# A change to a kernel

A Trainium2 kernel in Tile. Each change is traced through the code before it is run; then its result is given, and at the end why.

## The inputs

From the reference program:

~~~python
D_MODEL = 2048
BATCH = 1
SEQ = 256
DEPTH = 2
HEAD_DIM = 64
N_MIX_HEADS = D_MODEL // HEAD_DIM
A_HEADS = N_MIX_HEADS // 4
A_KV_HEADS = A_HEADS // 4
B_HEADS = N_MIX_HEADS // 4
C_HEADS = N_MIX_HEADS - A_HEADS - B_HEADS
C_KV_HEADS = C_HEADS // 4
A_W = A_HEADS * HEAD_DIM
A_KV_W = A_KV_HEADS * HEAD_DIM
B_W = B_HEADS * HEAD_DIM
C_W = C_HEADS * HEAD_DIM
C_KV_W = C_KV_HEADS * HEAD_DIM
MIX_WIDTH = A_W + B_W + C_W
IN_SIZES = [A_W, A_KV_W, A_KV_W, B_W, B_W, B_W, C_W, C_KV_W, C_KV_W]
IN_WIDTH = sum(IN_SIZES)
IN_SPLITS = [int(v) for v in np.cumsum(IN_SIZES)[:-1]]
WINDOW = 128
A_BLOCK = 128
T5_BUCKETS = 32
T5_MAX_DIST = 128
GRID_W = 64
NA_ROWS_MAX = 8
NA_COLS = 16
NA_QCOLS = 16
C_BLOCK = 128
ROPE_THETA = 10000.0
D_FF = 4 * D_MODEL
EPS = 1e-6
MASK_VALUE = -1e30
kernel_name = "hymba_style_hybrid_encoder"
_drawn_inputs = setup_inputs
def setup_inputs(seed: int = 0) -> dict:
    key = jax.random.key(seed)
    ks = jax.random.split(key, 16)
    f32 = jnp.float32
    def nrm(k, shape, scale):
        return jax.random.normal(k, shape, f32) * scale
    return {
        "x": nrm(ks[0], (BATCH, SEQ, D_MODEL), 1.0),
        "norm_mix": 1.0 + nrm(ks[1], (DEPTH, D_MODEL), 0.02),
        "w_in": nrm(ks[2], (DEPTH, D_MODEL, IN_WIDTH), D_MODEL ** -0.5),
        "a_sink": nrm(ks[3], (DEPTH, A_HEADS), 0.5),
        "t5_table": nrm(ks[4], (T5_BUCKETS, A_HEADS), 0.5),
        "b_rpb": nrm(ks[5], (DEPTH, B_HEADS, 2 * NA_ROWS_MAX - 1, 2 * NA_COLS - 1), 0.5),
        "c_q_gain": 1.0 + nrm(ks[6], (DEPTH, HEAD_DIM), 0.02),
        "c_k_gain": 1.0 + nrm(ks[7], (DEPTH, HEAD_DIM), 0.02),
        "out_gain_a": 1.0 + nrm(ks[8], (DEPTH, A_W), 0.02),
        "out_gain_b": 1.0 + nrm(ks[9], (DEPTH, B_W), 0.02),
        "out_gain_c": 1.0 + nrm(ks[10], (DEPTH, C_W), 0.02),
        "w_o": nrm(ks[11], (DEPTH, MIX_WIDTH, D_MODEL), MIX_WIDTH ** -0.5),
        "norm_mlp": 1.0 + nrm(ks[12], (DEPTH, D_MODEL), 0.02),
        "w_up": nrm(ks[13], (DEPTH, D_MODEL, D_FF), D_MODEL ** -0.5),
        "w_down": nrm(ks[14], (DEPTH, D_FF, D_MODEL), D_FF ** -0.5),
        "norm_final": 1.0 + nrm(ks[15], (D_MODEL,), 0.02),
    }
def setup_inputs(seed=0):
    import zlib
    import numpy as np
    out = dict(_drawn_inputs(seed))
    spreads = {}
    factors = {'a_sink': 8.0,
     'c_q_gain': 5.568,
     'c_k_gain': 5.201,
     'out_gain_a': 6.288,
     'out_gain_b': 6.2,
     'out_gain_c': 4.218,
     'norm_mlp': 3.061,
     'norm_final': 2.754}
    for name, (base, spread) in spreads.items():
        noise = np.random.default_rng([zlib.crc32(name.encode()), seed]).standard_normal(out[name].shape)
        drawn = base * np.exp(spread * noise) if base else spread * noise
        out[name] = __import__('jax').numpy.asarray(drawn.astype(out[name].dtype))
    for name, factor in factors.items():
        out[name] = (out[name] * factor).astype(out[name].dtype)
    return out
~~~

## The kernel

This version passes the check below.

~~~python
from collections import deque
from contextlib import ExitStack, nullcontext
import numpy as np
import concourse.bass as bass
import concourse.tile as tile
from concourse import mybir
from concourse._compat import with_exitstack
from concourse.masks import make_identity
F32 = mybir.dt.float32
F32R = mybir.dt.float32r
AF = mybir.ActivationFunctionType
ALU = mybir.AluOpType
AX = mybir.AxisListType
P = 128
D = 2048
L = 2
NT = 2
DFF = 8192
EPS = 1e-6
NEG = -1e30
NKB = D // P
IN_CHUNKS = ("qa", "kva", "kvc", "qc0", "qc1", "vb", "b0", "b1")
OUT_ORDER = "ACB"
GROUP_BLOCKS = {"A": (0, 1), "B": (2, 3), "C": (4, 5, 6, 7)}
def f(ap):
    return ap.bitcast(F32)
@with_exitstack
def tile_trunk(ctx: ExitStack, tc: tile.TileContext, x_in, w_in, w_o, w_up, w_down,
               gains, rowp, t5, rpb, gfin, cst, onehot, out):
    nc = tc.nc
    LOOK_LOAD, LOOK_SPLIT, BUDGET = 7, 2, 2.2
    N_WARM = 6
    D_X, D_S, D_SS, D_T, D_PV, D_QK, D_RQ, D_RK, D_SQ = 6.0, 6.0, 7.0, 18.0, 6.0, 6.0, 24.0, 16.0, 6.0
    cp = ctx.enter_context(tc.tile_pool(name="cp", bufs=1))
    wp = ctx.enter_context(tc.tile_pool(name="wp", bufs=1))
    dp = ctx.enter_context(tc.tile_pool(name="dp", bufs=1))
    sp = ctx.enter_context(tc.tile_pool(name="sp", bufs=1))
    pp = ctx.enter_context(tc.tile_pool(name="pp", bufs=1, space=bass.MemoryType.PSUM))
    drp = ctx.enter_context(tc.tile_pool(name="drp", bufs=1, space=bass.MemoryType.DRAM))
    uid = [0]
    def nm(s):
        uid[0] += 1
        return f"{s}_{uid[0]}"
    def big(dt, *shape):
        return dp.tile([P, *shape], dt, tag="big", bufs=24, name=nm("big"))
    def mid(dt, *shape):
        return dp.tile([P, *shape], dt, tag="mid", bufs=6, name=nm("mid"))
    def small(n):
        return sp.tile([P, n], F32, tag="small", bufs=24, name=nm("sm"))
    def mm_bank():
        return pp.tile([P, 512], F32, tag="bank", bufs=8, name=nm("mm"))
    def tr_bank():
        return pp.tile([P, 512], F32, tag="bank", bufs=8, name=nm("tr"))
    ident = cp.tile([P, P], F32, name="ident")
    make_identity(nc, ident)
    gn = cp.tile([P, L, 3, NKB], F32, name="gn")
    x = cp.tile([P, NT, D], F32, name="x")
    cs = cp.tile([P, 320], F32, name="cs")
    cos_t = cs[:, 0:128].rearrange("p (t d) -> p t d", t=NT)
    sin_t = cs[:, 128:256].rearrange("p (t d) -> p t d", t=NT)
    mask_b = cs[:, 256:320]
    rp = cp.tile([P, L, 136], F32, name="rp")
    ones = cp.tile([P, 64], F32, name="ones")
    nc.vector.memset(ones, 1.0)
    mhalf = cp.tile([P, 16], F32, name="mhalf")
    nc.vector.memset(mhalf, -0.5)
    zero1 = cp.tile([P, 1], F32, name="zero1")
    nc.vector.memset(zero1, 0.0)
    negsink = cp.tile([P, L, 8], F32, name="negsink")
    avec = drp.tile([8, 512], F32, name="avec")
    ctab, stab = {}, {}
    def load_x(c0, c1):
        nc.sync.dma_start(x[:, :, c0:c1], x_in[:, c0:c1].rearrange("(t p) d -> p t d", p=P))
    def setup_loads():
        nc.sync.dma_start(cs, cst)
        nc.sync.dma_start(rp, rowp.rearrange("p (l k) -> p l k", l=L))
    def setup_tables():
        nc.vector.tensor_scalar(negsink, rp[:, :, 0:8], -1.0, None, op0=ALU.mult)
        for l in range(L):
            nc.vector.tensor_scalar(rp[:, l, 8:72], rp[:, l, 8:72], 0.125, None, op0=ALU.mult)
            for which, off in (("q", 8), ("k", 72)):
                g = rp[:, l:l + 1, off:off + 64]
                c = cp.tile([P, NT, 64], F32, name=f"ctab_{which}{l}")
                s = cp.tile([P, NT, 64], F32, name=f"stab_{which}{l}")
                nc.vector.tensor_mul(c, cos_t, g.to_broadcast([P, NT, 64]))
                for a in range(4):
                    b = a ^ 1
                    nc.vector.tensor_mul(s[:, :, 16 * a:16 * a + 16], sin_t[:, :, 16 * a:16 * a + 16],
                                         g[:, :, 16 * b:16 * b + 16].to_broadcast([P, NT, 16]))
                ctab[which, l], stab[which, l] = c, s
    def setup_avec():
        t5x = cp.tile([33, 8], F32, name="t5x")
        nc.vector.memset(t5x[32:33, :], NEG)
        nc.sync.dma_start(t5x[0:32, :], t5)
        oh = dp.tile([33, 512], F32, tag="mid", bufs=6, name="oh")
        nc.sync.dma_start(oh, onehot)
        avs = dp.tile([8, 512], F32, tag="mid", bufs=6, name="avs")
        def mm():
            avp = tr_bank()
            nc.tensor.matmul(avp[0:8, :], t5x, oh, start=True, stop=True)
            nc.vector.tensor_copy(avs, avp[0:8, :])
            nc.sync.dma_start(avec, avs)
        add(mm, cost=0.9, delay=15.0)
    bgq = []
    flags = set()
    cur = [0.0]
    last_hi, h_act = [None], []
    class Piece:
        pass
    def add(fn, cost, after=(), delay=0):
        p = Piece()
        p.fn, p.cost, p.after, p.delay, p.at, p.done = fn, cost, after, delay, cur[0], None
        bgq.append(p)
        return p
    def emit(p):
        bgq.remove(p)
        cur[0] += p.cost
        p.done = cur[0]
        p.fn()
    def tick():
        cur[0] += 2.6
        spent = 0.0
        for p in list(bgq):
            if spent and spent + p.cost > BUDGET:
                break
            if any(q.done is None for q in p.after):
                continue
            t0 = max([q.done + d for q, d in zip(p.after, p.delay)]) if p.after else p.at + p.delay
            if t0 <= cur[0]:
                emit(p)
                spent += p.cost
    def need(flag):
        while flag not in flags:
            emit(bgq[0])
    def hprep(key, gcol, j, hT, ss, done, fin_rs, late=0):
        def sq():
            for t in range(NT):
                junk = mid(F32, 512)
                nc.scalar.activation(junk, x[:, t, j * 512:(j + 1) * 512], AF.Square, bias=zero1[:, 0:1],
                                     accum_out=ss[:, t * 4 + j:t * 4 + j + 1])
        def half(h):
            ps = tr_bank()
            psv = ps.rearrange("p (k t c) -> p k t c", k=2, t=NT)
            for kk in range(2):
                for t in range(NT):
                    c0 = (4 * j + 2 * h + kk) * P
                    nc.tensor.transpose(psv[:, kk, t, :], x[:, t, c0:c0 + P], ident)
            hh = big(F32R, 2, 2, 256)
            hT[2 * j + h] = hh
            kb = 4 * j + 2 * h
            gs = [gn[:, key, gcol, kb + kk:kb + kk + 1] for kk in range(2)]
            src = [ps[:, kk * 256:(kk + 1) * 256] for kk in range(2)]
            for kk in range(2):
                h_act.append(nc.scalar.activation(hh[:, 0, kk, :], src[kk], AF.Copy, scale=gs[kk]).ins)
            for kk in range(2):
                nc.vector.scalar_tensor_tensor(hh[:, 1, kk, :], src[kk], gs[kk], f(hh[:, 0, kk, :]),
                                               op0=ALU.mult, op1=ALU.subtract)
        def p0():
            half(0)
            flags.add((done, 2 * j))
        def p1():
            half(1)
            if not late:
                sums()
            flags.add((done, 2 * j + 1))
        def sums():
            if late:
                with tc.issue_after(last_hi[0]):
                    sq()
            else:
                sq()
            if j == 3:
                fin_rs()
        a = add(p0, 0.45, delay=D_X)
        add(p1, 0.45, after=(a,), delay=(0,))
        if late:
            add(sums, 0.0, delay=late)
    def mean_eps(ss, n_in, scale):
        tot = small(2)
        nc.vector.tensor_reduce(tot, ss.rearrange("p (t j) -> p t j", t=2), axis=AX.X, op=ALU.add)
        ms = small(2)
        nc.vector.tensor_scalar(ms, tot, scale, EPS, op0=ALU.mult, op1=ALU.add)
        return ms
    def rsqrt(ms, n):
        r = small(n)
        nc.gpsimd.tensor_tensor(r, ms, mhalf[:, 0:n], op=ALU.pow)
        return r
    def q_transposes(src, pr0, qT):
        ps = tr_bank()
        psv = ps.rearrange("p (k t c) -> p k t c", k=2, t=NT)
        for pr in range(2):
            for t in range(NT):
                nc.tensor.transpose(psv[:, pr, t, :], src[:, t, (pr0 + pr) * P:(pr0 + pr + 1) * P], ident)
        psr = ps.rearrange("p (k c) -> p k c", k=2)
        for par in range(2):
            lo, hi = 64 * par, 64 * par + 64
            nc.scalar.copy(qT[0:64, par::2, :], psr[lo:hi, :, :])
        for par in range(2):
            lo, hi = 64 * par, 64 * par + 64
            nc.vector.tensor_sub(qT[64:128, par::2, :], psr[lo:hi, :, :], f(qT[0:64, par::2, :]))
    def k_transposes(src, pr0, npr, kh, kl):
        ps = tr_bank()
        psv = ps.rearrange("p (k t c) -> p k t c", k=2, t=NT)
        for pr in range(npr):
            for t in range(NT):
                nc.tensor.transpose(psv[:, pr, t, :], src[:, t, (pr0 + pr) * P:(pr0 + pr + 1) * P], ident)
        psr = ps.rearrange("p (k c) -> p k c", k=2)[:, 0:npr, :]
        parts = [(slice(64 * half, 64 * half + 64), psr[64 * par:64 * par + 64], par)
                 for par in range(2) for half in range(2)]
        for rows, z, par in parts:
            nc.scalar.copy(kh[rows, par::2, :], z)
        for rows, z, par in parts:
            nc.vector.tensor_sub(kl[rows, par::2, :], z, f(kh[rows, par::2, :]))
    def v_split(ps, parts, t, r):
        src = [ps[:, c0:c0 + nh * 64].rearrange("p (h d) -> p h d", h=nh) for c0, nh, _ in parts]
        for s, (_, _, V) in zip(src, parts):
            nc.scalar.activation(V[:, t, :, 0, :], s, AF.Copy, scale=r)
        for s, (_, _, V) in zip(src, parts):
            nc.vector.scalar_tensor_tensor(V[:, t, :, 1, :], s, r, f(V[:, t, :, 0, :]),
                                           op0=ALU.mult, op1=ALU.subtract)
    def rope(raw, H, which, l, outs):
        n = NT * H
        sq = big(F32, NT * H * 64)
        flat = raw.rearrange("p t h d -> p (t h d)")
        nc.scalar.activation(sq, flat, AF.Square, bias=zero1[:, 0:1])
        s = small(n)
        nc.vector.tensor_reduce(s, sq.rearrange("p (a d) -> p a d", d=64), axis=AX.X, op=ALU.add)
        ms = small(n)
        if which == "k":
            nc.gpsimd.tensor_scalar(ms, s, 1.0 / 64, EPS, op0=ALU.mult, op1=ALU.add)
            r = rsqrt(ms, n)
            rv = raw.rearrange("p t h d -> p (t h) d")
            nc.gpsimd.tensor_mul(rv, rv, r.rearrange("p (a o) -> p a o", o=1).to_broadcast([P, n, 64]))
        t1 = big(F32, NT, H, 64)
        t2 = big(F32, NT, H, 64)
        ct, st = ctab[which, l], stab[which, l]
        for t in range(NT):
            cb = ct[:, t:t + 1, :].to_broadcast([P, H, 64])
            nc.gpsimd.tensor_mul(t1[:, t, :, :], raw[:, t, :, :], cb)
            for a in range(4):
                b = a ^ 1
                sb = st[:, t:t + 1, 16 * a:16 * a + 16].to_broadcast([P, H, 16])
                nc.gpsimd.tensor_mul(t2[:, t, :, 16 * a:16 * a + 16], raw[:, t, :, 16 * b:16 * b + 16], sb)
            outs(t, t1[:, t, :, :], t2[:, t, :, :])
        if which == "k":
            return
        nc.gpsimd.tensor_scalar(ms, s, 1.0 / 64, EPS, op0=ALU.mult, op1=ALU.add)
        r = sp.tile([P, n], F32, tag="rq", bufs=3, name=nm("rq"))
        nc.gpsimd.tensor_tensor(r, ms, mhalf[:, 0:n], op=ALU.pow)
        return r
    class Unit:
        pass
    last_s = []
    def queue_unit(u, *preps):
        after = list(preps) + last_s[-1:]
        sc = add(lambda: unit_scores(u), 0.87, after=after, delay=[D_S] * len(preps) + [D_SS])
        tr = add(lambda: unit_transp(u), 0.87, after=(sc,), delay=(D_T,))
        add(lambda: unit_pv(u), 0.87, after=(tr,), delay=(D_PV,))
        last_s.append(sc)
    def unit_scores(u):
        S = [mm_bank().rearrange("p (h c) -> p h c", h=2) for _ in range(2)]
        for s in range(4):
            qh, kh, qb = u.slot(s)
            st = u.qT[:, qh, qb * P:(qb + 1) * P]
            o = S[s // 2][:, s % 2, :]
            nc.tensor.matmul(o, st, u.kh[:, kh, :], start=True, stop=False)
            nc.tensor.matmul(o, st, u.kl[:, kh, :], start=False, stop=True)
        p = big(F32, 4, 256)
        u.p = p
        negm = small(4)
        sums = small(4)
        if u.kind == "C":
            for b in range(2):
                nc.vector.tensor_reduce(negm[:, 2 * b:2 * b + 2], S[b], axis=AX.X, op=ALU.max, negate=True)
            nc.vector.tensor_mul(negm, negm, u.rq)
            src = [S[s // 2][:, s % 2, :] for s in range(4)]
        else:
            for b in range(2):
                nc.vector.scalar_tensor_tensor(p[:, 2 * b:2 * b + 2, :], S[b], 0.125,
                                               u.bias(b), op0=ALU.mult, op1=ALU.add)
            if u.kind == "A":
                nm0 = small(4)
                nc.vector.tensor_reduce(nm0, p, axis=AX.X, op=ALU.max, negate=True)
                nc.vector.tensor_tensor(negm, nm0, negsink[:, u.l, 4 * u.kv:4 * u.kv + 4], op=ALU.min)
            else:
                nc.vector.tensor_reduce(negm, p, axis=AX.X, op=ALU.max, negate=True)
            src = [p[:, s, :] for s in range(4)]
        for s in range(4):
            nc.scalar.activation(p[:, s, :], src[s], AF.Exp, bias=negm[:, s:s + 1],
                                 scale=u.rq[:, s:s + 1] if u.kind == "C" else 1.0,
                                 accum_out=sums[:, s:s + 1])
        if u.kind == "A":
            es = small(4)
            nc.vector.tensor_sub(es, negm, negsink[:, u.l, 4 * u.kv:4 * u.kv + 4])
            nc.scalar.activation(es, es, AF.Exp, bias=zero1[:, 0:1])
            nc.vector.tensor_add(sums, sums, es)
        rs = small(4)
        nc.vector.reciprocal(rs, sums)
        for s in range(4):
            nc.gpsimd.tensor_scalar(p[:, s, :], p[:, s, :], rs[:, s:s + 1], 1.0, op0=ALU.mult, op1=ALU.mult)
    def unit_transp(u):
        u.ph = big(F32R, 2, 512)
        u.pl = big(F32R, 2, 512)
        for kb in range(2):
            ps = tr_bank()
            for s in range(4):
                c = u.col(s)
                nc.tensor.transpose(ps[:, c * P:(c + 1) * P], u.p[:, s, kb * P:(kb + 1) * P], ident)
            nc.scalar.copy(u.ph[:, kb, :], ps)
            nc.vector.tensor_sub(u.pl[:, kb, :], ps, f(u.ph[:, kb, :]))
    def unit_pv(u):
        ps = tr_bank()
        if u.kind == "B":
            for h in range(2):
                o = ps[:, h * 256:(h + 1) * 256]
                n = 0
                for kb in range(2):
                    for pt in (u.ph, u.pl):
                        nc.tensor.matmul(o, u.V[:, kb, u.vh[h], :, :], pt[:, kb, h * 256:(h + 1) * 256],
                                         start=n == 0, stop=n == 3)
                        n += 1
        else:
            n = 0
            for kb in range(2):
                for pt in (u.ph, u.pl):
                    nc.tensor.matmul(ps, u.V[:, kb, u.kv, :, :], pt[:, kb, :], start=n == 0, stop=n == 3)
                    n += 1
        ot = dp.tile([64, 512], F32, tag="mid", bufs=6, name=nm("ot"))
        nc.scalar.copy(ot, ps[64:128, :])
        raw = u.raw()
        for par in range(2):
            rows = slice(64 * par, 64 * par + 64)
            if u.kind == "B":
                nc.vector.tensor_add(raw[rows, u.blk, :], ps[0:64, par * 256:(par + 1) * 256],
                                     ot[:, par * 256:(par + 1) * 256])
            else:
                pv = ps.rearrange("p (h c) -> p h c", h=4)
                ov = ot.rearrange("p (h c) -> p h c", h=4)
                nc.vector.tensor_add(raw[rows, :, u.qb * P:(u.qb + 1) * P], pv[0:64, par::2, :], ov[:, par::2, :])
        if u.last:
            u.finish(raw)
    def mix_prep(l, grp, blk, raw, mixT, sqacc, done):
        m = big(F32R, 2, 2, 256)
        mixT[blk] = m
        for kk in range(2):
            g = gn[:, l, 1, 2 * blk + kk:2 * blk + kk + 1]
            nc.scalar.activation(m[:, 0, kk, :], raw[:, kk, :], AF.Copy, scale=g)
            nc.vector.scalar_tensor_tensor(m[:, 1, kk, :], raw[:, kk, :], g, f(m[:, 0, kk, :]),
                                           op0=ALU.mult, op1=ALU.subtract)
        sq = mid(F32, 2, 256)
        nc.gpsimd.tensor_mul(sq, raw, raw)
        first = blk == GROUP_BLOCKS[grp][0]
        if first:
            acc = sp.tile([P, 256], F32, tag="sqacc", bufs=3, name=nm("sqacc"))
            sqacc[grp] = acc
            nc.gpsimd.tensor_add(acc, sq[:, 0, :], sq[:, 1, :])
        else:
            acc = sqacc[grp]
            for kk in range(2):
                nc.gpsimd.tensor_add(acc, acc, sq[:, kk, :])
        if blk == GROUP_BLOCKS[grp][-1]:
            add(lambda: mix_rs(l, grp, acc, done), 0.45, delay=D_SQ)
            flags.add(("mix", l, grp))
    def mix_rs(l, grp, acc, done):
        ps = tr_bank()
        for t in range(NT):
            nc.tensor.matmul(ps[:, t * 64:(t + 1) * 64], acc[:, t * P:(t + 1) * P], ones, start=True, stop=True)
        ms = small(2)
        nc.vector.tensor_scalar(ms, ps[:, 0:128].rearrange("p (t c) -> p t c", t=2)[:, :, 0],
                                1.0 / (256 * len(GROUP_BLOCKS[grp])), EPS, op0=ALU.mult, op1=ALU.add)
        done["r" + grp] = rsqrt(ms, 2)
        flags.add(("mixr", l, grp))
    steps = []
    class Step:
        def __init__(self, src, kk, n, pre, mm):
            self.src, self.kk, self.n, self.pre, self.mm = src, kk, n, pre, mm
    def mode_b(banks, h_tile, wh, wl, sub, first, last, n=512, blocks=(0, 1)):
        for t in blocks:
            o = banks[t][:, 0:n]
            for i, kk in enumerate(sub):
                a_h = h_tile[i][:, 0, kk, t * P:(t + 1) * P]
                a_l = h_tile[i][:, 1, kk, t * P:(t + 1) * P]
                nc.tensor.matmul(o, a_h, wh[:, i, :], start=first and i == 0, stop=False)
                nc.tensor.matmul(o, a_h, wl[:, i, :], start=False, stop=False)
                nc.tensor.matmul(o, a_l, wh[:, i, :], start=False, stop=last and i == len(sub) - 1)
    state = {}
    def layer_steps(l):
        st = {"hT": [None] * 8, "ss": small(8), "mixT": [None] * 8, "sqacc": {}, "rg": {}, "V": {}, "q": {}, "k": {}}
        state[l] = st
        def rs_mix():
            st["r"] = rsqrt(mean_eps(st["ss"], 4, 1.0 / D), 2)
        def mlp_rs():
            st["r2"] = small(2)
            nc.vector.reciprocal(st["r2"], mean_eps(st["ss2"], 4, 1.0 / D))
        st["rs_mix"] = rs_mix
        def proj_evac(name, banks):
            r = st["r"]
            if name in ("b0", "b1"):
                qs = big(F32, NT, 512)
                for t in range(NT):
                    nc.scalar.activation(qs[:, t, :], banks[t], AF.Copy, scale=r[:, t:t + 1])
                qT, kh, kl = big(F32R, 4, 256), big(F32R, 4, 256), big(F32R, 4, 256)
                pq = add(lambda: q_transposes(qs, 0, qT), 0.45, delay=D_QK)
                i = int(name[1])
                pk = add(lambda: k_transposes(qs, 2, 2, kh, kl), 0.45, delay=D_QK)
                for u in range(2):
                    queue_unit(b_unit(l, st, 4 * i + 2 * u, qT, kh, kl), pq, pk)
            elif name == "vb":
                V = [big(F32R, NT, 4, 2, 64) for _ in range(2)]
                st["V"]["B"] = V
                for t in range(NT):
                    v_split(banks[t], [(0, 4, V[0]), (256, 4, V[1])], t, r[:, t:t + 1])
            elif name == "kvc":
                raw = mid(F32, NT, 4, 64)
                V = big(F32R, NT, 4, 2, 64)
                st["V"]["C"] = V
                for t in range(NT):
                    nc.scalar.activation(raw[:, t].rearrange("p h d -> p (h d)"), banks[t][:, 0:256], AF.Copy,
                                         scale=r[:, t:t + 1])
                    v_split(banks[t], [(256, 4, V)], t, r[:, t:t + 1])
                ks = mid(F32, NT, 256)
                def outs(t, a, b):
                    nc.gpsimd.tensor_add(ks[:, t, :].rearrange("p (h d) -> p h d", h=4), a, b)
                rope(raw, 4, "k", l, outs)
                kh, kl = big(F32R, 4, 256), big(F32R, 4, 256)
                st["k"]["C"] = (kh, kl)
                st["kC"] = add(lambda: k_transposes(ks, 0, 2, kh, kl), 0.45, delay=D_RK)
            elif name in ("qc0", "qc1"):
                raw = big(F32, NT, 8, 64)
                for t in range(NT):
                    nc.scalar.activation(raw[:, t].rearrange("p h d -> p (h d)"), banks[t], AF.Copy,
                                         scale=r[:, t:t + 1])
                qs = big(F32, NT, 512)
                def outs(t, a, b):
                    nc.gpsimd.tensor_add(qs[:, t, :].rearrange("p (h d) -> p h d", h=8), a, b)
                rq = rope(raw, 8, "q", l, outs)
                i = int(name[2])
                kh, kl = st["k"]["C"]
                for g in range(2):
                    qT = big(F32R, 4, 256)
                    pq = add(lambda g=g, qT=qT: q_transposes(qs, 2 * g, qT), 0.45, delay=D_RQ)
                    for qb in range(2):
                        c0 = qb * 8 + 4 * g
                        queue_unit(g_unit(l, st, "C", 2 * i + g, qb, qT, kh, kl, st["V"]["C"],
                                          rq=rq[:, c0:c0 + 4]), pq, st["kC"])
            elif name == "qa":
                qs = big(F32, NT, 512)
                for t in range(NT):
                    nc.scalar.activation(qs[:, t, :], banks[t], AF.Copy, scale=r[:, t:t + 1])
                st["q"]["A"], st["qA"] = [], []
                for g in range(2):
                    qT = big(F32R, 4, 256)
                    st["q"]["A"].append(qT)
                    st["qA"].append(add(lambda g=g, qT=qT: q_transposes(qs, 2 * g, qT), 0.45, delay=2))
            else:
                ks = mid(F32, NT, P)
                V = mid(F32R, NT, 2, 2, 64)
                for t in range(NT):
                    nc.scalar.activation(ks[:, t, :], banks[t][:, 0:P], AF.Copy, scale=r[:, t:t + 1])
                    v_split(banks[t], [(128, 2, V)], t, r[:, t:t + 1])
                kh, kl = mid(F32R, 2, 256), mid(F32R, 2, 256)
                pk = add(lambda: k_transposes(ks, 0, 1, kh, kl), 0.3, delay=D_QK)
                for g in range(2):
                    bias = bias_a(g)
                    for qb in range(2):
                        queue_unit(g_unit(l, st, "A", g, qb, st["q"]["A"][g], kh, kl, V, bias), st["qA"][g], pk)
        ti = 0
        for name in IN_CHUNKS:
            wide = name != "kva"
            nk = 2 if wide else 4
            nst = NKB // nk
            n = 512 if wide else 256
            box = {}
            for k in range(nst):
                src = w_in[l, ti]
                ti += 1
                def pre(k=k, nk=nk):
                    need((("mix", l), (k * nk + nk - 1) // 2))
                def mm(wh, wl, k=k, nk=nk, nst=nst, n=n, box=box, name=name):
                    if k == 0:
                        box["b"] = [mm_bank(), mm_bank()]
                    hts = [st["hT"][(k * nk + i) // 2] for i in range(nk)]
                    mode_b(box["b"], hts, wh, wl, [(k * nk + i) % 2 for i in range(nk)], k == 0, k == nst - 1, n)
                    if k == nst - 1:
                        proj_evac(name, box["b"])
                steps.append(Step(src, nk, n, pre, mm))
        st["hT2"], st["ss2"] = [None] * 8, small(8)
        i = 0
        for grp in OUT_ORDER:
            blks = GROUP_BLOCKS[grp]
            for j in range(4):
                box = {}
                for bi, blk in enumerate(blks):
                    src = w_o[l, i]
                    i += 1
                    def pre(grp=grp):
                        need(("mix", l, grp))
                    def mm(wh, wl, grp=grp, j=j, bi=bi, blk=blk, nb=len(blks), box=box):
                        if bi == 0:
                            box["b"] = [mm_bank(), mm_bank()]
                        mode_b(box["b"], [st["mixT"][blk]] * 2, wh, wl, [0, 1], bi == 0, bi == nb - 1)
                        if bi == nb - 1:
                            need(("mixr", l, grp))
                            r = st["rg"]["r" + grp]
                            for t in range(NT):
                                xs = x[:, t, j * 512:(j + 1) * 512]
                                nc.vector.scalar_tensor_tensor(xs, box["b"][t], r[:, t:t + 1], xs,
                                                               op0=ALU.mult, op1=ALU.add)
                            if grp == OUT_ORDER[-1]:
                                hprep(l, 2, j, st["hT2"], st["ss2"], ("mlp", l), mlp_rs)
                    steps.append(Step(src, 2, 512, pre, mm))
        uT = {}
        def up_steps(g):
            for c in range(2):
                fc = 2 * g + c
                box = {}
                for k in range(8):
                    def pre(k=k):
                        need((("mlp", l), k))
                    def mm(wh, wl, k=k, fc=fc, box=box):
                        if k == 0:
                            box["b"] = [mm_bank() for _ in range(4)]
                        ht = st["hT2"][k]
                        for kk in range(2):
                            for fs in range(4):
                                sh = wh[:, kk, fs * P:(fs + 1) * P]
                                nc.tensor.matmul(box["b"][fs].rearrange("p (s c) -> p s c", s=2), sh, ht[:, :, kk, :],
                                                 start=k == 0 and kk == 0, stop=False, skip_group_check=True)
                            for fs in range(4):
                                sl = wl[:, kk, fs * P:(fs + 1) * P]
                                nc.tensor.matmul(box["b"][fs][:, 0:256], sl, ht[:, 0, kk, :],
                                                 start=False, stop=k == 7 and kk == 1, skip_group_check=True)
                        if k == 7:
                            for b in range(2):
                                a = mid(F32, 512)
                                for i in range(2):
                                    o, ai = box["b"][2 * b + i], a[:, i * 256:(i + 1) * 256]
                                    nc.scalar.copy(ai, o[:, 256:512])
                                    nc.vector.tensor_add(ai, ai, o[:, 0:256])
                                nc.vector.scalar_tensor_tensor(a, a, 0.0, a, op0=ALU.max, op1=ALU.mult)
                                u = big(F32R, 2, 2, 256)
                                uf = u.rearrange("p s k c -> p s (k c)")
                                nc.scalar.copy(uf[:, 0, :], a)
                                nc.vector.tensor_sub(uf[:, 1, :], a, f(uf[:, 0, :]))
                                uT[2 * fc + b] = u
                    steps.append(Step(w_up[l, fc * 8 + k], 2, 512, pre, mm))
        def down_steps(g):
            for j in range(4):
                box = {}
                for k in range(4):
                    def mm(wh, wl, j=j, k=k, box=box):
                        if k == 0:
                            box["b"] = [mm_bank(), mm_bank()]
                            box["w"] = []
                        final = l == L - 1 and g == 7 and j == 3
                        hts = [uT[4 * g + k]] * 2
                        mode_b(box["b"], hts, wh, wl, [0, 1], k == 0, k == 3, blocks=(0,) if final else (0, 1))
                        box["w"].append((hts, wh, wl))
                        if k < 3:
                            return
                        def evac(t):
                            xs = x[:, t, j * 512:(j + 1) * 512]
                            nc.vector.scalar_tensor_tensor(xs, box["b"][t], st["r2"][:, t:t + 1], xs,
                                                           op0=ALU.mult, op1=ALU.add)
                        if final:
                            evac(0)
                            final_block(0)
                            tail = [mm_bank(), mm_bank()]
                            for c in range(2):
                                cols = slice(c * 256, c * 256 + 256)
                                for i, (hts, vh, vl) in enumerate(box["w"]):
                                    mode_b([None, tail[c]], hts, vh[:, :, cols], vl[:, :, cols], [0, 1],
                                           i == 0, i == 3, n=256, blocks=(1,))
                                xs = x[:, 1, 1536 + c * 256:1792 + c * 256]
                                nc.vector.scalar_tensor_tensor(xs, tail[c][:, 0:256], st["r2"][:, 1:2], xs,
                                                               op0=ALU.mult, op1=ALU.add)
                                square_cols(1, 1536 + c * 256, 256, fin["ss"][:, 7 + c:8 + c])
                            final_block(1)
                            return
                        evac(0)
                        evac(1)
                        if g == 7:
                            layer_end(l, j)
                    steps.append(Step(w_down[l, (g * 4 + j) * 4 + k], 2, 512, None, mm))
        up_steps(0)
        for g in range(8):
            if g < 7:
                up_steps(g + 1)
            down_steps(g)
    def layer_end(l, j):
        if l + 1 < L:
            st = state[l + 1]
            hprep(l + 1, 0, j, st["hT"], st["ss"], ("mix", l + 1), st["rs_mix"])
        else:
            final_chunk(j)
    fin = {}
    def final_chunk(j):
        if not fin:
            fin["ss"] = small(9)
            fin["g"] = [big(F32, 1024) for _ in range(2)]
            for h in range(2):
                nc.sync.dma_start(fin["g"][h], gfin[:, h * 1024:(h + 1) * 1024])
        for t in range(NT):
            square(j, t)
            xs = x[:, t, j * 512:(j + 1) * 512]
            nc.gpsimd.tensor_mul(xs, xs, fin["g"][j // 2][:, (j % 2) * 512:(j % 2) * 512 + 512])
    def square(j, t):
        square_cols(t, j * 512, 512, fin["ss"][:, t * 4 + j:t * 4 + j + 1])
    def square_cols(t, c, n, acc):
        junk = mid(F32, 512)
        nc.scalar.activation(junk[:, 0:n], x[:, t, c:c + n], AF.Square, bias=zero1[:, 0:1], accum_out=acc)
    def final_block(t):
        if t == 0:
            square(3, t)
        tot = small(1)
        nc.vector.tensor_reduce(tot, fin["ss"][:, 4 * t:4 * t + 4 + t], axis=AX.X, op=ALU.add)
        ms = small(1)
        nc.vector.tensor_scalar(ms, tot, 1.0 / D, EPS, op0=ALU.mult, op1=ALU.add)
        r = rsqrt(ms, 1)
        o = out[t * P:(t + 1) * P, :]
        nc.scalar.activation(x[:, t, 1024:1536], x[:, t, 1024:1536], AF.Copy, scale=r)
        xs = x[:, t, 1536:2048]
        nc.vector.scalar_tensor_tensor(xs, xs, r, fin["g"][1][:, 512:1024], op0=ALU.mult, op1=ALU.mult)
        nc.scalar.dma_start(o[:, 1024:2048], x[:, t, 1024:2048])
        nc.vector.tensor_scalar(x[:, t, 0:1024], x[:, t, 0:1024], r, None, op0=ALU.mult)
        nc.sync.dma_start(o[:, 0:1024], x[:, t, 0:1024])
    def bias_a(kv):
        tb = sp.tile([P, 4, 384], F32, tag="bias", bufs=2, name=nm("biasA"))
        nc.sync.dma_start(tb, bass.AP(tensor=avec.tensor, offset=avec.offset + kv * 4 * 512,
                                        ap=[[1, P], [512, 4], [1, 384]]))
        return tb
    def g_unit(l, st, kind, kv, qb, qT, kh, kl, V, bias=None, rq=None):
        u = Unit()
        u.rq = rq
        u.kind, u.l, u.kv, u.qb, u.qT, u.kh, u.kl, u.V = kind, l, kv, qb, qT, kh, kl, V
        u.slot = lambda s: (s, kv, qb)
        u.col = lambda s: s
        u.bias = lambda b: bias[:, 2 * b:2 * b + 2, qb * P:qb * P + 256][:, :, ::-1]
        u.last = qb == 1
        key = ("raw", kind, kv)
        def raw():
            if key not in st:
                st[key] = mid(F32, 2, 256)
            return st[key]
        u.raw = raw
        blk = kv + GROUP_BLOCKS[kind][0]
        u.finish = lambda r: mix_prep(l, kind, blk, r, st["mixT"], st["sqacc"], st["rg"])
        return u
    def b_unit(l, st, h0, qT, kh, kl):
        u = Unit()
        u.kind, u.l, u.qT, u.kh, u.kl = "B", l, qT, kh, kl
        hq = h0 % 4
        u.slot = lambda s: (hq + s % 2, hq + s % 2, s // 2)
        u.col = lambda s: (s % 2) * 2 + s // 2
        u.vh = [hq, hq + 1]
        tb = sp.tile([P, 2, 6 * 127], F32, tag="bias", bufs=2, name=nm("biasB"))
        for rr in range(2):
            off = ((l * 8 + h0) * 15 + rr + 4) * 127
            nc.sync.dma_start(tb[64 * rr:64 * rr + 64, :, 0:699], bass.AP(
                tensor=rpb.tensor, offset=rpb.offset + off, ap=[[1, 64], [15 * 127, 2], [1, 699]]))
        tc_ = big(F32, 2, 6, 64)
        for h in range(2):
            nc.gpsimd.tensor_add(tc_[:, h], tb[:, h].rearrange("p (a b) -> p a b", b=127)[:, :, 0:64],
                                 mask_b.rearrange("p (o d) -> p o d", o=1).to_broadcast([P, 6, 64]))
        tf = tc_.rearrange("p h a b -> p h (a b)")
        u.bias = lambda b: tf[:, :, b * P:b * P + 256][:, :, ::-1]
        blk = h0 // 4
        key = ("raw", "B", blk)
        u.blk = (h0 // 2) % 2
        u.last = u.blk == 1
        def raw():
            if key not in st:
                st[key] = mid(F32, 2, 256)
            return st[key]
        u.raw = raw
        u.V = st["V"]["B"][h0 // 4]
        u.finish = lambda r: mix_prep(l, "B", blk + GROUP_BLOCKS["B"][0], r, st["mixT"], st["sqacc"], st["rg"])
        return u
    for l in range(L):
        layer_steps(l)
    raw_t, hi_t, lo_t = {}, {}, {}
    def load(i, halves=False):
        s = steps[i]
        w = wp.tile([P, s.kk, s.n], F32, tag="wraw", bufs=6, name=nm("wraw"))
        src = s.src.rearrange("p (k n) -> p k n", k=s.kk)
        for part in ([slice(0, 1), slice(1, 2)] if halves else [slice(0, s.kk)]):
            nc.sync.dma_start(w[:, part], src[:, part])
        raw_t[i] = w
    def split(i):
        s = steps[i]
        w = raw_t.pop(i)
        h = wp.tile([P, s.kk, s.n], F32R, tag="whi", bufs=4, name=nm("whi"))
        lo = wp.tile([P, s.kk, s.n], F32R, tag="wlo", bufs=4, name=nm("wlo"))
        for part in ([slice(0, 1), slice(1, 2)] if i < 1 else [slice(0, s.kk)]):
            with tc.issue_after(h_act[-1]) if i < 2 else nullcontext():
                last_hi[0] = nc.scalar.copy(h[:, part], w[:, part]).ins
            nc.vector.tensor_sub(lo[:, part], w[:, part], f(h[:, part]))
        hi_t[i], lo_t[i] = h, lo
    st0 = state[0]
    nl = ns = 0
    warm = cp.tile([P, 512], F32R, name="warm")
    nc.vector.memset(f(warm), 0.0)
    wb = mm_bank()
    for _ in range(N_WARM):
        nc.tensor.matmul(wb, warm[:, 0:P], warm, start=True, stop=True)
    load_x(0, 256)
    nc.scalar.dma_start(gn, gains.rearrange("p (l k b) -> p l k b", l=L, k=3))
    load(0, halves=True)
    load_x(256, 512)
    load(1)
    nl = 2
    for j in range(4):
        if j:
            load_x(j * 512, (j + 1) * 512)
            load(nl)
            nl += 1
        hprep(0, 0, j, st0["hT"], st0["ss"], ("mix", 0), st0["rs_mix"], 6.0 + 4.0 * j)
    emit(bgq[0])
    for _ in range(N_WARM // 2):
        nc.tensor.matmul(wb, warm[:, 0:P], warm, start=True, stop=True)
    split(0)
    ns = 1
    for i, s in enumerate(steps):
        while nl < min(len(steps), i + LOOK_LOAD):
            load(nl)
            nl += 1
        if s.pre:
            s.pre()
        while ns < min(len(steps), i + LOOK_SPLIT) and i:
            split(ns)
            ns += 1
        s.mm(hi_t.pop(i), lo_t.pop(i))
        if i == 2:
            setup_loads()
            setup_avec()
        if i == 8:
            setup_tables()
        tick()
def _bucket_onehot():
    rel = 255 - np.arange(512)
    n = np.abs(rel)
    nf = np.maximum(n, 1).astype(np.float32)
    large = 8 + (np.log(nf / np.float32(8)) / np.float32(np.log(16.0)) * np.float32(8) + np.float32(1e-5)).astype(np.int32)
    large = np.minimum(large, 15)
    b = np.where(rel > 0, 16, 0) + np.where(n < 8, n, large)
    b = np.where(n <= 128, b, 32)
    return (np.arange(33)[:, None] == b[None, :]).astype(np.float32)
def _consts():
    c = np.zeros((P, 320), np.float32)
    tok = np.arange(256)
    freqs = np.float32(10000.0) ** (-np.arange(0, 32, 2, dtype=np.float32) / np.float32(32))
    for t in range(NT):
        tk = tok[t * P:(t + 1) * P]
        for ax, pos in ((0, tk // 64), (1, tk % 64)):
            ang = pos.astype(np.float32)[:, None] * freqs[None, :]
            co, si = np.cos(ang.astype(np.float64)), np.sin(ang.astype(np.float64))
            o = t * 64 + ax * 32
            c[:, o:o + 16] = co
            c[:, o + 16:o + 32] = co
            c[:, 128 + o:128 + o + 16] = -si
            c[:, 128 + o + 16:128 + o + 32] = si
    col = np.arange(P) % 64
    start = np.clip(col - 8, 0, 48)[:, None]
    key = 63 - np.arange(64)[None, :]
    c[:, 256:320] = np.where((key >= start) & (key < start + 16), 0.0, NEG)
    return c
def _in_columns():
    r = np.arange
    qa, ka, va, qb, kb, vb, qc, kc, vc = 0, 512, 640, 768, 1280, 1792, 2304, 3328, 3584
    cols = {
        "vb": r(vb, vb + 512),
        "b0": np.concatenate([r(qb, qb + 256), r(kb, kb + 256)]),
        "b1": np.concatenate([r(qb + 256, qb + 512), r(kb + 256, kb + 512)]),
        "kvc": r(kc, vc + 256),
        "qc0": r(qc, qc + 512),
        "qc1": r(qc + 512, qc + 1024),
        "qa": r(qa, qa + 512),
        "kva": r(ka, va + 128),
    }
    return [cols[n] for n in IN_CHUNKS]
def _pack(w, nk):
    K, n = w.shape
    return w.reshape(K // (P * nk), nk, P, n).transpose(0, 2, 1, 3).reshape(K // (P * nk), P, nk * n)
def _pack_inputs(inp):
    a = {k: np.asarray(v) for k, v in inp.items()}
    cols = _in_columns()
    o = {}
    o["x"] = a["x"].reshape(256, D)
    o["w_in"] = np.stack([np.concatenate([_pack(a["w_in"][l][:, c], 2 if len(c) == 512 else 4) for c in cols])
                          for l in range(L)])
    rows = {"A": 0, "B": 512, "C": 1024}
    width = {"A": 512, "B": 512, "C": 1024}
    o["w_o"] = np.stack([np.concatenate([
        _pack(a["w_o"][l][rows[g]:rows[g] + width[g], j * 512:(j + 1) * 512], 2)
        for g in OUT_ORDER for j in range(4)]) for l in range(L)])
    o["w_up"] = np.stack([np.concatenate([_pack(a["w_up"][l][:, j * 512:(j + 1) * 512], 2) for j in range(16)])
                          for l in range(L)])
    o["w_down"] = np.stack([np.concatenate([
        _pack(a["w_down"][l][g * 1024:(g + 1) * 1024, j * 512:(j + 1) * 512], 2)
        for g in range(8) for j in range(4)]) for l in range(L)])
    og = np.concatenate([a["out_gain_a"], a["out_gain_b"], a["out_gain_c"]], axis=1)
    gains = np.stack([a["norm_mix"], og, a["norm_mlp"]], axis=1)
    o["gains"] = gains.reshape(L, 3, NKB, P).transpose(3, 0, 1, 2).reshape(P, L * 3 * NKB)
    rowp = np.concatenate([a["a_sink"], a["c_q_gain"], a["c_k_gain"]], axis=1)
    o["rowp"] = np.broadcast_to(rowp.reshape(1, L * 136), (P, L * 136))
    o["t5"] = a["t5_table"]
    fl = a["b_rpb"][:, :, ::-1, ::-1]
    o["rpb"] = np.pad(fl, ((0, 0), (0, 0), (0, 0), (48, 48))).reshape(L * 8, 15 * 127)
    o["gfin"] = np.broadcast_to(a["norm_final"].reshape(1, D), (P, D))
    o["cst"] = _consts()
    o["onehot"] = _bucket_onehot()
    return {k: np.ascontiguousarray(v) for k, v in o.items()}
_ORDER = ["x", "w_in", "w_o", "w_up", "w_down", "gains", "rowp", "t5", "rpb", "gfin", "cst", "onehot"]
_OUTS = [((256, D), "float32")]
def _build(nc, packed):
    from concourse import mybir as _mybir
    args, arrays = [], {}
    for name in _ORDER:
        a = packed[name]
        arrays[f"in_{name}_dram"] = a
        args.append(nc.dram_tensor(f"in_{name}_dram", a.shape, _mybir.dt.from_np(a.dtype), kind="ExternalInput").ap())
    for i, (shape, dtype) in enumerate(_OUTS):
        dt = _mybir.dt.from_np(np.dtype(dtype))
        args.append(nc.dram_tensor(f"out_{i}_dram", shape, dt, kind="ExternalOutput").ap())
    with tile.TileContext(nc) as tc:
        tile_trunk(tc, *args)
    return arrays
def kernel(**inputs):
    import concourse.bacc as _bacc
    from concourse.bass_utils import run_bass_kernel_spmd as _run
    nc = _bacc.Bacc("TRN2", target_bir_lowering=False, num_devices=1)
    arrays = _build(nc, _pack_inputs(inputs))
    r = _run(nc, [arrays], core_ids=[0])
    return r.results[0]["out_0_dram"].reshape(1, 256, D)
~~~

## The check

Each version is built for the chip and then run in the instruction-level simulator with its race detector on. The run must end, and the outputs must be finite and agree with the reference within bounds. A version can fail by a data race, a semaphore race, a deadlock, NaN or inf, wrong values, a read of memory that it has not written, or a refusal by the build. The simulator fills memory that was never written with NaN and refuses most reads of bytes that still belong to an earlier tile. Tile gives a tile its slot at its first write; tiles of one tag take their slots in the order in which the code first writes them, while other ready work may be reordered; a deadlock over slots is found when the kernel is built. The race detector takes semaphore waits and drains, with what follows from them, as order. Queue order serves between TensorE's matmuls and transposes, except in the row-tile case below; on another engine it does not order a compute instruction's write after an earlier compute instruction's read, whatever the distance. It also counts as data races, when nothing orders them, two engines on one PSUM bank and 32-partition quadrant, reads included; two matmuls from different row tiles of one tiling mode into one bank and quadrant; and two Pool instructions in which different Q7 cores both read or both write the same 16 partitions, the cores being counted from each operand's start partition. A wait on an engine's compute instruction covers its earlier compute instructions. Most reads of SBUF or PSUM bytes last written under another tensor's name are refused, padding included.

## Change 1, to the kernel above

~~~diff
--- before.py
+++ after.py
@@ -48,9 +48,9 @@
     def small(n):
         return sp.tile([P, n], F32, tag="small", bufs=24, name=nm("sm"))
     def mm_bank():
-        return pp.tile([P, 512], F32, tag="bank", bufs=8, name=nm("mm"))
+        return pp.tile([P, 512], F32, tag="mm", bufs=4, name=nm("mm"))
     def tr_bank():
-        return pp.tile([P, 512], F32, tag="bank", bufs=8, name=nm("tr"))
+        return pp.tile([P, 512], F32, tag="tr", bufs=4, name=nm("tr"))
     ident = cp.tile([P, P], F32, name="ident")
     make_identity(nc, ident)
     gn = cp.tile([P, L, 3, NKB], F32, name="gn")
@@ -104,7 +104,7 @@
     bgq = []
     flags = set()
     cur = [0.0]
-    last_hi, h_act = [None], []
+    last_hi, last_mm, h_act = [None], [None], []
     class Piece:
         pass
     def add(fn, cost, after=(), delay=0):
@@ -132,6 +132,8 @@
     def need(flag):
         while flag not in flags:
             emit(bgq[0])
+    def halves(rows):
+        return rows.rearrange("p k (s c) -> p s k c", s=2)
     def hprep(key, gcol, j, hT, ss, done, fin_rs, late=0):
         def sq():
             for t in range(NT):
@@ -145,8 +147,9 @@
                 for t in range(NT):
                     c0 = (4 * j + 2 * h + kk) * P
                     nc.tensor.transpose(psv[:, kk, t, :], x[:, t, c0:c0 + P], ident)
-            hh = big(F32R, 2, 2, 256)
-            hT[2 * j + h] = hh
+            rows = big(F32R, 2, 512)
+            hT[2 * j + h] = rows
+            hh = halves(rows)
             kb = 4 * j + 2 * h
             gs = [gn[:, key, gcol, kb + kk:kb + kk + 1] for kk in range(2)]
             src = [ps[:, kk * 256:(kk + 1) * 256] for kk in range(2)]
@@ -258,7 +261,7 @@
         add(lambda: unit_pv(u), 0.87, after=(tr,), delay=(D_PV,))
         last_s.append(sc)
     def unit_scores(u):
-        S = [mm_bank().rearrange("p (h c) -> p h c", h=2) for _ in range(2)]
+        S = [tr_bank().rearrange("p (h c) -> p h c", h=2) for _ in range(2)]
         for s in range(4):
             qh, kh, qb = u.slot(s)
             st = u.qT[:, qh, qb * P:(qb + 1) * P]
@@ -382,7 +385,7 @@
                 a_l = h_tile[i][:, 1, kk, t * P:(t + 1) * P]
                 nc.tensor.matmul(o, a_h, wh[:, i, :], start=first and i == 0, stop=False)
                 nc.tensor.matmul(o, a_h, wl[:, i, :], start=False, stop=False)
-                nc.tensor.matmul(o, a_l, wh[:, i, :], start=False, stop=last and i == len(sub) - 1)
+                last_mm[0] = nc.tensor.matmul(o, a_l, wh[:, i, :], start=False, stop=last and i == len(sub) - 1).ins
     state = {}
     def layer_steps(l):
         st = {"hT": [None] * 8, "ss": small(8), "mixT": [None] * 8, "sqacc": {}, "rg": {}, "V": {}, "q": {}, "k": {}}
@@ -479,7 +482,7 @@
                 def mm(wh, wl, k=k, nk=nk, nst=nst, n=n, box=box, name=name):
                     if k == 0:
                         box["b"] = [mm_bank(), mm_bank()]
-                    hts = [st["hT"][(k * nk + i) // 2] for i in range(nk)]
+                    hts = [halves(st["hT"][(k * nk + i) // 2]) for i in range(nk)]
                     mode_b(box["b"], hts, wh, wl, [(k * nk + i) % 2 for i in range(nk)], k == 0, k == nst - 1, n)
                     if k == nst - 1:
                         proj_evac(name, box["b"])
@@ -510,8 +513,8 @@
                                 hprep(l, 2, j, st["hT2"], st["ss2"], ("mlp", l), mlp_rs)
                     steps.append(Step(src, 2, 512, pre, mm))
         uT = {}
-        def up_steps(g):
-            for c in range(2):
+        def up_steps(g, cs):
+            for c in cs:
                 fc = 2 * g + c
                 box = {}
                 for k in range(8):
@@ -519,16 +522,16 @@
                         need((("mlp", l), k))
                     def mm(wh, wl, k=k, fc=fc, box=box):
                         if k == 0:
-                            box["b"] = [mm_bank() for _ in range(4)]
+                            box["b"] = [tr_bank() for _ in range(4)]
                         ht = st["hT2"][k]
                         for kk in range(2):
                             for fs in range(4):
-                                sh = wh[:, kk, fs * P:(fs + 1) * P]
-                                nc.tensor.matmul(box["b"][fs].rearrange("p (s c) -> p s c", s=2), sh, ht[:, :, kk, :],
+                                nc.tensor.matmul(box["b"][fs], wh[:, kk, fs * P:(fs + 1) * P], ht[:, kk, :],
                                                  start=k == 0 and kk == 0, stop=False, skip_group_check=True)
+                        for kk in range(2):
                             for fs in range(4):
-                                sl = wl[:, kk, fs * P:(fs + 1) * P]
-                                nc.tensor.matmul(box["b"][fs][:, 0:256], sl, ht[:, 0, kk, :],
+                                nc.tensor.matmul(box["b"][fs][:, 0:256], wl[:, kk, fs * P:(fs + 1) * P],
+                                                 ht[:, kk, 0:256],
                                                  start=False, stop=k == 7 and kk == 1, skip_group_check=True)
                         if k == 7:
                             for b in range(2):
@@ -544,8 +547,8 @@
                                 nc.vector.tensor_sub(uf[:, 1, :], a, f(uf[:, 0, :]))
                                 uT[2 * fc + b] = u
                     steps.append(Step(w_up[l, fc * 8 + k], 2, 512, pre, mm))
-        def down_steps(g):
-            for j in range(4):
+        def down_steps(g, js):
+            for j in js:
                 box = {}
                 for k in range(4):
                     def mm(wh, wl, j=j, k=k, box=box):
@@ -582,11 +585,12 @@
                         if g == 7:
                             layer_end(l, j)
                     steps.append(Step(w_down[l, (g * 4 + j) * 4 + k], 2, 512, None, mm))
-        up_steps(0)
+        up_steps(0, (0, 1))
         for g in range(8):
-            if g < 7:
-                up_steps(g + 1)
-            down_steps(g)
+            for c in range(2):
+                if g < 7:
+                    up_steps(g + 1, (c,))
+                down_steps(g, (2 * c, 2 * c + 1))
     def layer_end(l, j):
         if l + 1 < L:
             st = state[l + 1]
@@ -716,8 +720,6 @@
             nl += 1
         hprep(0, 0, j, st0["hT"], st0["ss"], ("mix", 0), st0["rs_mix"], 6.0 + 4.0 * j)
     emit(bgq[0])
-    for _ in range(N_WARM // 2):
-        nc.tensor.matmul(wb, warm[:, 0:P], warm, start=True, stop=True)
     split(0)
     ns = 1
     for i, s in enumerate(steps):
@@ -735,7 +737,8 @@
             setup_avec()
         if i == 8:
             setup_tables()
-        tick()
+        with tc.issue_after(last_mm[0]) if i < 4 else nullcontext():
+            tick()
 def _bucket_onehot():
     rel = 255 - np.arange(512)
     n = np.abs(rel)
~~~

### Trace

1. The hunks, in the diff's order.
 - `mm_bank` moves to tag "mm", 4 slots. `tr_bank` moves to tag "tr", 4 slots. Both were tag "bank", 8 slots.
 - `last_mm` and `halves(rows)` are added. `halves` is a view of [P,2,512] as p s k c.
 - `hprep` allocates `rows = big(F32R, 2, 512)`, stores it in `hT`, and writes through `halves`.
 - `unit_scores` takes its two score banks from "tr".
 - `mode_b` records its last matmul in `last_mm`.
 - The projection reads `hT` through `halves`.
 - `up_steps(g, cs)` takes four "tr" banks, reads `ht[:, kk, :]`, and issues its high and low products in two `kk` loops.
 - `down_steps(g, js)` is interleaved with the up steps.
 - The second warm-up loop is removed.
 - `tick()` sits under `tc.issue_after(last_mm[0])` for i < 4.

2. PSUM size. Each tile is [P,512] fp32, 2 KiB, one bank. 4 + 4 tiles fill 8 banks, and the Trainium skill (PSUM page) gives 8 banks of 2 KiB per partition. The space fits exactly.

3. The `hT` layout. `rows` holds, for each kk, columns 0:256 for s=0 (high) and 256:512 for s=1 (low). `half` writes `hh[:, 0, kk, :]` and `hh[:, 1, kk, :]`, so all 1024 columns are written before use. The up matmul reads `ht[:, kk, :]`, giving 512 contiguous columns of high then low, and the second product reads `ht[:, kk, 0:256]`, the high part. The bank's columns 0:256 and 256:512 keep their meaning for `nc.scalar.copy(ai, o[:, 256:512])`. The values match.

4. Accumulation flags in the up step. `start=k == 0 and kk == 0` covers all 512 columns of the bank. Later matmuls have start False, and the low products write 0:256 after that start in TensorE order. The stop flag falls at k=7, kk=1, on the last matmul of each bank. This closes.

5. Order of up and down. `up_steps(0, (0, 1))` gives `uT[0..3]`. For g=0: up(1, c=0), down j=0,1, up(1, c=1), down j=2,3. Down g reads `uT[4 * g + k]`, which needs fc=2g and 2g+1, both finished in the previous trip. At g=7 only down runs, and j=3 is still last, so `final` and `layer_end` keep their order. The parameter `cs` shadows the constants tile only inside `up_steps`, which does not use that tile.

6. "mm" slots. `wb` is written by the warm-ups only and its slot frees after them. A projection, output or down step holds two. The final step writes `box["b"][0]`, `tail[0]` and `tail[1]`; `box["b"][1]` is never written there. Four slots suffice. The removed warm-ups wrote only `wb`, which nothing reads.

7. `issue_after(last_mm[0])` for i < 4. `s.mm` runs `mode_b` at i=0, so the value is set. The named matmul reads `hT` tiles whose pieces were emitted earlier in the code. The edge points backward only.

8. "tr" slots in the attention pieces. `unit_scores` writes two tiles, read by reductions, adds and exponentials of the same unit. `unit_transp` writes one per kb, and `unit_pv` and `q_transposes` one each. Each is evacuated within its own piece, so no tile waits for a later piece.

9. "tr" slots in the up step. Its four tiles come at k=0 by `box["b"] = [tr_bank() for _ in range(4)]`. They are evacuated only under `if k == 7`. From k=0 to k=7 all four "tr" slots belong to them. Question: does any other "tr" tile, needed by k=1..7, come first-written between? The candidate is `half` in `hprep`: `ps = tr_bank()`.

10. When the `hprep` pieces for the MLP are emitted. The last output group in `OUT_ORDER = "ACB"` is B, with two blocks, so each j takes two steps. `hprep(l, 2, j, ...)` is called at the end of the second, and only adds pieces: `a = add(p0, 0.45, delay=D_X)` with D_X = 6.0, then p1 after it. For j=3 this happens in the very last output step, at time T. The `need(("mixr", l, grp))` in that step comes before the add, so it cannot emit them.

11. The tick after that step sets cur to T + 2.6. Other pieces emitted in it add their cost: after the first, the budget keeps the sum within 2.2, and a single piece costs at most 0.9. So cur is at most T + 4.8, below the needed T + 6. The j=3 p0 is not emitted there.

12. The next step is up, fc=0, k=0. Its `pre` is `need((("mlp", l), 0))`, which emits `bgq[0]` only until flag 0 is set. That flag comes from j=0's p0, which stands ahead of j=3's pieces in the queue, so this cannot emit j=3 either. Then `mm` runs and its matmuls first-write the four "tr" tiles.

13. The j=3 p0 is emitted later: by a tick after k=0 or k=1 as time passes T + 6, or at latest by `need((("mlp", l), 6))` before k=6. In either case its `ps = tr_bank()` is a fifth "tr" tile, first written by transposes after the four up tiles in code. Tiles of one tag are first written in code order, so it cannot pass them.

14. The cycle. The j=3 transposes need a "tr" slot. A slot frees only when an up tile has its last accessor, the k=7 matmuls and the copies after them. The k=6 matmul reads `st["hT2"][6]`, written by the scalar copies out of that fifth tile. So k=6 waits on the transposes, and the transposes wait on k=7 of the same accumulation. Reordering other ready work does not help, since no release lies outside the loop. The free "mm" slots are another tag and cannot be lent. In the older code one tag of eight left four banks for the transposes.

15. Weighing. Layout, flags, order and space close. The slot cycle of step 14 is met in layer 0 at the first up chunk on every schedule, because steps 11 and 12 put the up tiles first by arithmetic. A deadlock over slots is found while the kernel is built, before any value exists. The forecast is a deadlock on the "tr" tag.

Verdict before the run: it deadlocks (chance of passing: 3 in 100).

### Result

The version deadlocked.

~~~text
DeadlockException: Deadlock detected!
Tile biasB_2021_10750 (needed by I-10751, InstDMACopy from kernel.py::663) is waiting for a slot of tag 'bias' of pool 'sp' (bufs=2); all of that tag's slots are held by biasA_1727_9379, biasA_1728_9381.
Tile tr_689_3372 (needed by I-3373, InstMatmult from kernel.py::149) is waiting for a slot of tag 'tr' of pool 'pp' (bufs=4); all of that tag's slots are held by tr_685_3352, tr_686_3353, tr_687_3354, tr_688_3355.
Tile whi_731_3602 (needed by I-3604, InstTensorCopy from kernel.py::700) is waiting for a slot of tag 'whi' of pool 'wp' (bufs=4); all of that tag's slots are held by whi_711_3492, whi_714_3514, whi_717_3536, whi_724_3576.
Tile wraw_733_3622 (needed by I-3623, InstDMACopy from kernel.py::691) is waiting for a slot of tag 'wraw' of pool 'wp' (bufs=6); all of that tag's slots are held by wraw_707_3468, wraw_710_3490, wraw_713_3512, wraw_716_3534, wraw_723_3574, wraw_730_3600.
If the tiles on a line above must be live at the same time, raise bufs= for their tag or give some of them another tag.
  line 835, in kernel: arrays = _build(nc, _pack_inputs(inputs))
  line 828, in _build: with tile.TileContext(nc) as tc:
~~~

## Trying a fix

Step 14 found this fault: the waiting matmult I-3373 at line 149 is the transpose in `half`, whose tile `tr_689_3372` is its fifth "tr" tile, and `tr_685_3352` to `tr_688_3355` are the four up tiles. "mm" has room in that window, so `half` can move there.

~~~diff
--- before.py
+++ after.py
@@ -142,5 +142,5 @@
                                      accum_out=ss[:, t * 4 + j:t * 4 + j + 1])
         def half(h):
-            ps = tr_bank()
+            ps = mm_bank()
             psv = ps.rearrange("p (k t c) -> p k t c", k=2, t=NT)
             for kk in range(2):
~~~

A projection, output or down accumulation holds two "mm" banks, and a `half` adds one that is evacuated within its piece, so at most three of four are live; `wb` is finished before. In the up steps "mm" is otherwise free. The mixing pieces that use "tr" are drained by `need(("mixr", l, grp))` before the first up step. PSUM stays at eight banks. The remaining risk is a different fault that the build deadlock hid. Chance of passing: 88 in 100.

The patched version passed the check.

The run confirms that the patched version builds and passes the check; it was not run on a chip. The patch cures the fault by letting the `half` transposes take an "mm" slot while the up chunk holds "tr". It adds no wait by name and keeps every hunk of change 1. What it gives up is spare "mm" room, since preparation now shares those four slots with the two-bank accumulations. No hunk was tested alone.

## Why change 1 failed

The rule is printed with the check: tiles of one tag are first written in code order, and a cycle over slots is found at build. In the passing kernel the single tag "bank" had `bufs=8`, so the up chunk's four tiles left four banks beside them, and the transposes that feed its later steps always found one. The split into two tags of four, together with the move of the up chunk's banks from `mm_bank()` to `tr_bank()`, the tag of the `half` transposes, removed that reserve. Had the up chunk stayed on "mm", its tiles would not have held the slots that those transposes need.

On a chip. The build stops while the instructions are being ordered, so no program exists and nothing reaches a chip.

The trace in hindsight. Steps 9 to 14 decided the case, and they hold. The result narrows step 13's choice: the names 688 and 689 are adjacent, while loads and splits between later steps would have taken names of their own, so the transposes were likely emitted in the tick right after k=0. The patched version passes with the transposes on the other tag, which agrees with step 14 that the "tr" slots alone closed the loop.

To carry over. When one shared PSUM tag is split in two, or tiles move to another tag, check every accumulation that holds all slots of its new tag across several steps: any tile of that tag that a queued producer of its later operands still has to write closes a slot cycle.
